# A change to a kernel

A Trainium2 kernel in raw Bass. Each change is traced through the code before it is run; then its result is given, and at the end why.

## The inputs

From the reference program:

~~~python
D_MODEL = 1024
BATCH = 1
SEQ = 512
DEPTH = 1
N_HEADS = 16
HEAD_DIM = 64
N_KV = 4
HPG = N_HEADS // N_KV
ATTN_DIM = N_HEADS * HEAD_DIM
KV_DIM = N_KV * HEAD_DIM
CMP_BLOCK = 32
CMP_STRIDE = 16
CMP_HIDDEN = 256
SEL_BLOCK = 64
N_SEL = 16
WINDOW = 512
Q_BLOCK = 128
FORCE_BONUS = 1e4
LRU_WIDTH = 1024
LRU_BLOCKS = 16
LRU_BW = LRU_WIDTH // LRU_BLOCKS
CONV_W = 4
LRU_C = 8.0
D_FF = -(-8 * D_MODEL // 768) * 256
IN_DIM = ATTN_DIM + 6 * KV_DIM + 3 * N_HEADS + 2 * LRU_WIDTH + 2 * D_MODEL
EPS = 1e-6
DEPTH_2 = 2
GRID_W = 64
ROPE_THETA = 10000.0
NEG_INF = -1e30
N_GROUPS = 4
GROUP_WIDTH = D_MODEL // N_GROUPS
MIX_WIDTH = N_GROUPS * GROUP_WIDTH
D_FF_2 = 256 * ((8 * D_MODEL // 3 + 255) // 256)
NA_HEAD_DIM = 64
NA_HEADS = GROUP_WIDTH // NA_HEAD_DIM
NA_KH = 8
NA_KW = 16
MLA_HEADS = 4
MLA_V = GROUP_WIDTH // MLA_HEADS
MLA_NOPE = 64
MLA_ROPE = 32
MLA_Q_RANK = D_MODEL // 4
MLA_KV_RANK = D_MODEL // 8
DIFF_HEADS = 4
DIFF_V = GROUP_WIDTH // DIFF_HEADS
def setup_inputs(seed=0):
    out = dict(first_inputs(seed))
    for name, value in second_inputs(seed + 1).items():
        if name != "x":
            out[name + "_2"] = value
    return out
def setup_inputs(seed=0):
    import zlib
    import numpy as np
    out = dict(_drawn_inputs(seed))
    spreads = {}
    factors = {'norm1_g': 4.44,
     'q_norm_g': 8.0,
     'k_norm_g': 8.0,
     'cmp_pos_k': 8.0,
     'cmp_b1_k': 8.0,
     'cmp_b2_k': 8.0,
     'cmp_b1_v': 6.263,
     'cmp_b2_v': 3.48,
     'lru_ba': 8.0,
     'lru_bi': 8.0,
     'norm2_g': 3.509,
     'na_q_norm_2': 4.889,
     'na_k_norm_2': 4.862,
     'mla_q_lat_norm_2': 4.467,
     'mla_q_norm_2': 5.121,
     'mla_k_norm_2': 4.423,
     'diff_q_norm_2': 5.297,
     'diff_k_norm_2': 7.058,
     'diff_subln_2': 2.979,
     'gqa_q_norm_2': 6.218,
     'gqa_k_norm_2': 5.61,
     'ffn2_norm_2': 2.892,
     't5_bias_2': 3.555,
     'na_rpb_2': 4.652}
    for name, (base, spread) in spreads.items():
        noise = np.random.default_rng([zlib.crc32(name.encode()), seed]).standard_normal(out[name].shape)
        drawn = base * np.exp(spread * noise) if base else spread * noise
        out[name] = __import__('jax').numpy.asarray(drawn.astype(out[name].dtype))
    for name, factor in factors.items():
        out[name] = (out[name] * factor).astype(out[name].dtype)
    return out
~~~

## The kernel

This version passes the check below. Parts that the changes do not touch are left out, as marked.

~~~python
from contextlib import ExitStack
import math
import numpy as np
import concourse.bass as bass
from concourse import mybir
F32 = mybir.dt.float32
F32R = mybir.dt.float32r
ACT = mybir.ActivationFunctionType
ALU = mybir.AluOpType
AX = mybir.AxisListType
P = 128
T = 512
TB = T // P
D = 1024
KC = D // P
F = 2816
FC = F // P
EPS = 1e-6
RING = 4
AHEAD = 3
UNIT = KC * P
NH, NG, HPG, HD = 16, 4, 4, 64
ATT = NH * HD
KV = NG * HD
CMP_L, CMP_S, CMP_H = 32, 16, 256
NCMP = T // CMP_S - 1
LRU = 1024
O_KV = ATT
O_GATE = O_KV + 6 * KV
O_LRUX = O_GATE + 3 * NH
O_LRUG = O_LRUX + LRU
O_MERGE = O_LRUG + LRU
IN1 = O_MERGE + 2 * D
CONV = 4
LAYERS = 2
GRID = 64
ROWS = T // GRID
GW = 256
O_A, O_B = 0, 768
O_C = O_B + 256 + 128 + 32
O_D = O_C + 768
IN2 = O_D + 512
MQ, MKV, MN, MR = 256, 128, 64, 32
MD = MN + MR
BUCKETS, MAXDIST = 32, 128
BIG = 1e30
class Signal:
    def __init__(self, sem):
        self.sem, self.total, self.base = sem, 0, 0
    def up(self, times=1, by=1):
        self.total += times * by
        return self.sem, by
    def at(self, n):
        return self.sem, n + self.base
    def all(self):
        return self.sem, self.total
class Kernel:
    pass
def vector_rows():
    rows, at = {}, [0, 0]
    def add(t, name, n):
# ... lines 62 to 161 left out
def plan_weights(k, w):
    plan = []
    def unit(*loads):
        plan.append(list(loads))
    def block(m, kc0, kc, col, cols):
        unit((lambda s: s[:, 0:kc * cols].rearrange("p (c m) -> p c m", c=kc), m[:, kc0:kc0 + kc, col:col + cols]))
    def halves(m, col_a, col_b):
        def view(h):
            return lambda s: s.rearrange("p (c m) -> p c m", c=KC)[:, :, 64 * h:64 * h + 64]
        unit((view(0), m[:, :, col_a:col_a + 64]), (view(1), m[:, :, col_b:col_b + 64]))
# ... lines 172 to 188 left out
    for name in ("cmp_w1_k", "cmp_w1_v"):
        w1 = w[name][0].rearrange("l d f -> (l d) f").rearrange("(j p) f -> p j f", p=P)
        for j in range(0, 16, 4):
            unit((lambda s: s.rearrange("p (j f) -> p j f", j=4), w1[:, j:j + 4, :]))
    for c in range(KC):
        block(m, 0, KC, O_LRUX + c * P, P)
        block(m, 0, KC, O_LRUG + c * P, P)
    wa, wl, wo = (rows_by_chunk(w[n][0]) for n in ("w_o_attn", "w_o_lru", "w_out"))
    for j in range(KC):
        block(m, 0, KC, O_MERGE + j * P, P)
        block(m, 0, KC, O_MERGE + D + j * P, P)
        block(wa, 0, KC, j * P, P)
        block(wl, 0, KC, j * P, P)
    for j in range(KC):
        block(wo, 0, KC, j * P, P)
    ffn(w["w_gate"][0], w["w_up"][0], w["w_down"][0])
    for l in range(LAYERS):
        ffn(w["ffn1_w_gate_2"][l], w["ffn1_w_up_2"][l], w["ffn1_w_down_2"][l])
        m2 = rows_by_chunk(w["w_in_2"][l])
        for c in range(4):
            block(m2, 0, KC, O_A + c * P, P)
        for c in range(3):
            block(m2, 0, KC, O_B + c * P, P)
        for c in range(4):
            block(m2, 0, KC, O_C + c * P, P)
        for j in range(2):
            halves(m2, O_D + j * HD, O_D + (2 + j) * HD)
        block(m2, 0, KC, O_D + 256, P)
        for c in (4, 5):
            block(m2, 0, KC, O_A + c * P, P)
        block(m2, 0, KC, O_B + 384 - 64, 96)
        for c in (4, 5):
            block(m2, 0, KC, O_C + c * P, P)
        block(m2, 0, KC, O_D + 384, P)
        block(rows_by_chunk(w["mla_w_uq_2"][l]), 0, 2, 0, 4 * MD)
        block(rows_by_chunk(w["mla_w_ukv_2"][l]), 0, 1, 0, 4 * P)
        wo2 = rows_by_chunk(w["w_out_2"][l])
        for j in range(KC):
            block(wo2, 0, KC, j * P, P)
        ffn(w["ffn2_w_gate_2"][l], w["ffn2_w_up_2"][l], w["ffn2_w_down_2"][l])
    return plan
def plan_landings(k, plan):
    k.landed_need, k.entries, k.load_next = [], list(plan), 0
    landed = [0] * RING
    for entry in plan:
        for loads in ([len(entry)] if isinstance(entry, list) else [1] * (2 * FC)):
            slot = len(k.landed_need) % RING
            landed[slot] += 16 * loads
            k.landed_need.append(landed[slot])
    k.units = len(k.landed_need)
def load_weights(k, upto):
    @k.block.sync
    def _(sp):
        while k.entries and k.load_next < upto:
            entry, n = k.entries.pop(0), k.load_next
# ... lines 244 to 250 stand in the diff
                continue
# ... lines 252 to 258 stand in the diff
            k.load_next += 2 * FC
def act_split(k, act, n, shift=0):
    slot = n % RING
    act.wait_ge(k.raw_landed[slot], shift * 4 + k.landed_need[n])
    if n >= RING:
        act.wait_ge(k.units_done.sem, shift + (n - RING + 1))
    k.nc.scalar.copy(k.whi[:, slot, :], k.raw[:, slot, :]).then_inc(k.hi_split.sem, 1)
# ... lines 266 to 272 stand in the diff
        act_split(k, act, k.act_next)
        k.act_next += 1
def dve_splits(k, dve, n):
    while k.dve_next <= min(n, k.units - 1):
        dve_split(k, dve, k.dve_next)
        k.dve_next += 1
def products(k, out, slot, kcs, cols, col0, hi, lo, start=True, stop=True, stride=None, before=None):
    mm, stride = k.nc.tensor.matmul, stride or cols
    for kc in range(kcs):
        if before is not None:
            before(kc)
        a = kc * stride + col0
        whi, wlo = k.whi[:, slot, a:a + cols], k.wlo[:, slot, a:a + cols]
        mm(out, whi, hi(kc), start=start and kc == 0, stop=False)
        mm(out, wlo, hi(kc), start=False, stop=False)
        last = mm(out, whi, lo(kc), start=False, stop=stop and kc == kcs - 1)
    return last
def stage(k):
    for s in k.signals:
        s.base = s.total
def handover(k, pe_waits=True):
    k.phase += 1
    n = k.phase
    done = {"tensor": k.pe_finished.sem, "scalar": k.act_finished.sem, "vector": k.dve_finished.sem,
            "gpsimd": k.pool_finished.sem}
    @k.block.tensor
    def _(pe):
        pe.drain().then_inc(k.pe_finished.sem, 1)
        for other in ("scalar", "vector", "gpsimd") if pe_waits else ():
            pe.wait_ge(done[other], n)
    @k.block.scalar
    def _(act):
        act.drain().then_inc(k.act_finished.sem, 1)
        for other in ("tensor", "vector", "gpsimd"):
            act.wait_ge(done[other], n)
    @k.block.vector
    def _(dve):
        dve.drain().then_inc(k.dve_finished.sem, 1)
        for other in ("tensor", "scalar", "gpsimd"):
            dve.wait_ge(done[other], n)
# ... lines 313 to 318 left out
def update(k, make, write, written, gain, units=0):
    nc = k.nc
    stage(k)
    n0, per = k.unit, units // KC
# ... lines 323 to 337 left out
    def _(act):
        for j in range(KC):
            act_splits(k, act, n0 + (j + 1) * per - 1 + AHEAD)
# ... lines 341 to 351 left out
    def _(dve):
        def low(j):
            dve.wait_ge(*k.h_hi.at(j + 1))
            nc.vector.scalar_tensor_tensor(out=k.hlo[:, j, :], in0=k.xT[:, j, :], scalar=gain[:, j:j + 1],
                                           in1=k.hhi[:, j, :].bitcast(F32), op0=ALU.mult, op1=ALU.subtract)\
                .then_inc(*k.h_lo.up())
        for j in range(KC):
            dve_splits(k, dve, n0 + (j + 1) * per - 1 + AHEAD)
# ... lines 360 to 366 left out
    k.unit += units
def add_product(k, hi, lo, kcs, scale, ready):
    nc, n0, c0, per = k.nc, k.unit, k.chunk, len(kcs)
    sem, total = ready.all()
    def make(pe, j):
# ... lines 372 to 375 left out
        for u, kc in enumerate(kcs):
            n = n0 + j * per + u
            pe.wait_ge(k.lo_split.sem, n + 1)
            products(k, k.bank[(c0 + j) % 4][:, :], n % RING, kc, P, 0, lambda c, at=at: hi(at + c),
                     lambda c, at=at: lo(at + c), start=u == 0, stop=u == per - 1,
                     before=None if j else lambda c, at=at: input_ready(at + c)).then_inc(k.units_done.sem, 1)
            at += kc
    def write(dve, j):
        dve.wait_ge(k.units_done.sem, n0 + (j + 1) * per)
# ... lines 385 to 388 left out
def ffn(k, scale, gain):
    nc = k.nc
    stage(k)
    with ExitStack() as mem:
        def sb(name, shape, dt=F32):
            return mem.enter_context(nc.sbuf_tensor(k.name(name), shape, dt))
        uhi, ulo = sb("uhi", [P, FC, T], F32R), sb("ulo", [P, FC, T], F32R)
        gate, up, th = sb("gate", [P, 2, T]), sb("up", [P, 2, T]), sb("th", [P, 2, T])
        n0, c0, loops = k.unit, k.chunk, FC // 2
        bank = [k.bank[(c0 + u) % 4] for u in range(4)]
        @k.block.tensor
        def _(pe):
            pe.wait_ge(*k.h_lo.all())
            with pe.Fori(0, loops) as i:
                for u in range(4):
                    pe.wait_ge(k.lo_split.sem, i * 4 + (n0 + u + 1))
                    pe.wait_ge(k.acc_read.sem, i * 4 + (c0 + u - 3))
                    products(k, bank[u][:, :], (n0 + u) % RING, KC, P, 0, lambda c: k.hhi[:, c, :],
                             lambda c: k.hlo[:, c, :]).then_inc(k.units_done.sem, 1)
        @k.block.scalar
        def _(act):
            act_splits(k, act, n0 + AHEAD - 1)
            with act.Fori(0, loops) as i:
                for e in range(2):
                    for u in (2 * e, 2 * e + 1):
                        act_split(k, act, n0 + u + AHEAD, i * 4)
# ... lines 415 to 418 left out
                    nc.scalar.copy(uhi[:, bass.ds(i * 2 + e, 1), :], gate[:, e:e + 1, :])\
# ... lines 420 to 422 left out
        def _(dve):
            dve.wait_ge(*k.rinv_ready.all())
            dve_splits(k, dve, n0 + AHEAD - 1)
            with dve.Fori(0, loops) as i:
                for e in range(2):
                    u = 2 * e
                    dve_split(k, dve, n0 + u + AHEAD, i * 4)
                    dve.wait_ge(k.units_done.sem, i * 4 + (n0 + u + 1))
                    nc.vector.tensor_tensor(gate[:, e, :], bank[u][:, :], k.rinv[:, :], ALU.mult)\
                        .then_inc(k.acc_read.sem, 1)
                    dve_split(k, dve, n0 + u + 1 + AHEAD, i * 4)
                    dve.wait_ge(k.units_done.sem, i * 4 + (n0 + u + 2))
# ... lines 435 to 444 left out
                    nc.vector.tensor_tensor(ulo[:, bass.ds(i * 2 + e, 1), :], gate[:, e:e + 1, :],
                                            uhi[:, bass.ds(i * 2 + e, 1), :].bitcast(F32), ALU.subtract)\
                        .then_inc(*k.u_lo.up(loops))
            k.dve_next += 2 * FC
        k.unit += 2 * FC
# ... lines 450 to 453 left out
def project(k, chunks, into, heads, norms=None):
    nc = k.nc
    stage(k)
    n0, c0 = k.unit, k.chunk
# ... lines 458 to 468 left out
    def _(pe):
        pe.wait_ge(*k.h_lo.all())
        for c in range(n + 1):
            if c < n:
                rows = chunks[c]["rows"]
                pe.wait_ge(k.lo_split.sem, n0 + c + 1)
                if c0 + c >= 4:
                    pe.wait_ge(k.acc_read.sem, c0 + c - 3)
                products(k, bank(c)[0:rows, :], (n0 + c) % RING, KC, rows, 0, lambda j: k.hhi[:, j, :],
                         lambda j: k.hlo[:, j, :]).then_inc(k.units_done.sem, 1)
# ... lines 479 to 499 left out
    def _(act):
        for c in range(n + 1):
            act_splits(k, act, n0 + min(c, n - 1) + AHEAD)
            if c < n:
# ... lines 504 to 511 left out
                if "blocks" in ch:
                    both, hi, _, _ = ch["blocks"]
                    act.wait_ge(*k.both_ready.at(blocked.index(c) + 1))
                    nc.scalar.copy(hi, both).then_inc(*k.dup_hi.up())
                if "gather" in ch:
                    act.wait_ge(k.acc_read.sem, c0 + c + 1)
                    for out, src in ch["gather"]:
                        last = nc.scalar.copy(out, src)
# ... lines 520 to 522 left out
            if c == scaled:
# ... lines 524 to 527 left out
                nc.scalar.copy(rhi[0:heads, :], rn[0:heads, :]).then_inc(*k.rn_split.up())
            for i in beside(c):
                if "reorder" in items[i]:
                    act.wait_ge(*k.xn_done.at(i + 1))
                    nc.scalar.copy(*items[i]["reorder"]).then_inc(*k.reordered.up())
    @k.block.vector
    def _(dve):
# ... lines 535 to 546 left out
        def low(c):
            both, hi, lo, _ = chunks[c]["blocks"]
            dve.wait_ge(*k.dup_hi.at(blocked.index(c) + 1))
            nc.vector.tensor_tensor(lo, both, hi.bitcast(F32), ALU.subtract).then_inc(*k.dup_lo.up())
        for c in range(n + 1):
            dve_splits(k, dve, n0 + min(c, n - 1) + AHEAD)
            if c < n:
# ... lines 554 to 558 left out
                dve.wait_ge(k.units_done.sem, n0 + c + 1)
# ... lines 560 to 565 left out
            if c == scaled:
# ... lines 567 to 569 left out
                nc.vector.tensor_tensor(rlo[0:heads, :], rn[0:heads, :], rhi[0:heads, :].bitcast(F32), ALU.subtract)\
# ... lines 571 to 576 left out
    k.unit += n
# ... lines 578 to 594 left out
def copy_tiles(k, act, chunk):
    for b in range(0, len(chunk["turn"]), 4):
# ... lines 597 to 603 left out
        k.nc.scalar.copy(chunk["tiles"][:, b:b + 4], src).then_inc(k.tiles_copied.sem, 1)
def head_scales(k, rn, rhi, rlo, heads):
# ... lines 606 to 619 left out
    def _(act):
        act.wait_ge(*inverted)
        nc.scalar.copy(rhi[0:heads, :], rn[0:heads, :]).then_inc(*k.rn_split.up())
    high = k.rn_split.all()
    @k.block.vector
    def _(dve):
        dve.wait_ge(*high)
        nc.vector.tensor_tensor(rlo[0:heads, :], rn[0:heads, :], rhi[0:heads, :].bitcast(F32), ALU.subtract)\
            .then_inc(*k.rn_ready.up())
def normalize(k, items, back, rhi, rlo, heads, tmp=None):
# ... lines 630 to 653 left out
    def _(act):
        for i in range(n):
            it = items[i]
            if "split" in it:
                act.wait_ge(*k.xn_done.at(i + 1))
                nc.scalar.copy(it["split"][0], it["out"]).then_inc(*k.lat_hi.up())
    @k.block.vector
    def _(dve):
# ... lines 662 to 672 left out
        for i in range(n):
# ... lines 674 to 688 left out
            if "split" in it:
                s = splits.index(i)
                dve.wait_ge(*k.lat_hi.at(s + 1))
                nc.vector.tensor_tensor(it["split"][1], it["out"], it["split"][0].bitcast(F32), ALU.subtract)\
# ... lines 693 to 704 left out
def attention(k, groups, mem, builds=(), bias_ready=None, ready=None, splits=None):
    nc = k.nc
    stage(k)
    sb = lambda name, shape: mem.enter_context(nc.sbuf_tensor(k.name(name), shape, F32))
# ... lines 709 to 756 left out
    def _(act):
        todo = list(builds)
        for t in range(n + 1):
# ... lines 760 to 771 left out
            if t >= 1:
# ... lines 773 to 776 left out
                nc.scalar.copy(probT[:, v % 3, 0:width[v]], k.bank[4 + v % 2][:, 0:width[v]])\
# ... lines 778 to 894 left out
def first_block(k, w):
    nc = k.nc
    with ExitStack() as block_mem:
        def sb(name, shape, dt=F32, mem=block_mem, side=None):
            return mem.enter_context(nc.sbuf_tensor(k.name(name), shape, dt, side=side))
        with ExitStack() as att_mem:
# ... lines 901 to 907 left out
            q_mem = att_mem.enter_context(ExitStack())
            with ExitStack() as scale_mem:
# ... lines 910 to 913 left out
                with ExitStack() as dup_mem:
                    dhi = [sb(f"dhi{b}", [P, CMP_S, 32, NG], F32R, dup_mem) for b in range(2)]
                    dlo = [sb(f"dlo{b}", [P, CMP_S, 32, NG], F32R, dup_mem) for b in range(2)]
                    with ExitStack() as mem:
                        first_projection(k, mem, otok, kT, vals, gates, dhi, dlo, back, scales)
                        handover(k)
                    with ExitStack() as mem:
# ... lines 921 to 923 left out
                cmp_mem = ExitStack()
# ... lines 925 to 934 left out
            with ExitStack() as mem:
# ... lines 936 to 946 left out
def first_projection(k, mem, otok, kT, vals, gates, dhi, dlo, back, scales):
    nc = k.nc
    sb = lambda name, shape: mem.enter_context(nc.sbuf_tensor(k.name(name), shape, F32))
# ... lines 950 to 991 left out
def causal_attention(k, mem, q, kT, vals, gates, otok):
    nc = k.nc
    sb = lambda name, shape: mem.enter_context(nc.sbuf_tensor(k.name(name), shape, F32))
# ... lines 995 to 1012 left out
def turn_split(k, tok, hi, lo):
# ... lines 1014 to 1025 left out
    def _(act):
        for c in range(KC):
            act.wait_ge(*k.side_turned.at(c + 1))
            nc.scalar.copy(hi[:, c, :], k.bank[c % 4][:, :]).then_inc(*k.side_hi.up())
    @k.block.vector
    def _(dve):
        for c in range(KC):
            dve.wait_ge(*k.side_hi.at(c + 1))
            nc.vector.tensor_tensor(lo[:, c, :], k.bank[c % 4][:, :], hi[:, c, :].bitcast(F32), ALU.subtract)\
# ... lines 1035 to 1039 left out
def compress(k, w, mem, dhi, dlo, kcmp, vcmp, gates):
    nc = k.nc
    sb = lambda name, shape, dt=F32: mem.enter_context(nc.sbuf_tensor(k.name(name), shape, dt))
# ... lines 1043 to 1048 left out
    n0 = k.unit
# ... lines 1050 to 1066 left out
    def _(pe):
# ... lines 1068 to 1073 left out
        for b in range(2):
            for j in range(16):
                n = n0 + 4 * b + j // 4
                if j % 4 == 0:
                    pe.wait_ge(k.lo_split.sem, n + 1)
                v = 2 * j // CMP_S
                tokens = lambda t: t[:, j, v:v + NCMP, :].rearrange("p n g -> p (n g)")
                at, slot = (j % 4) * CMP_H, n % RING
                out, whi, wlo = k.bank[b][0:cols, 0:CMP_H], k.whi[:, slot, at:at + CMP_H], k.wlo[:, slot, at:at + CMP_H]
                nc.tensor.matmul(out, tokens(dhi[b]), whi, start=j == 0, stop=False)
                nc.tensor.matmul(out, tokens(dhi[b]), wlo, start=False, stop=False)
                last = nc.tensor.matmul(out, tokens(dlo[b]), whi, start=False, stop=False)
                if j % 4 == 3:
                    last.then_inc(k.units_done.sem, 1)
# ... lines 1088 to 1108 left out
    def _(act):
        act_splits(k, act, n0 + 3 + AHEAD)
        nc.scalar.activation(gates[:, :, :], gates[:, :, :], ACT.Tanh, scale=0.5).then_inc(*k.gate_tanh.up())
        act_splits(k, act, n0 + 4 + AHEAD)
        on_act(act, 0)
        on_act_tanh(act, 0)
        act_splits(k, act, n0 + 7 + AHEAD)
        act.wait_ge(*k.hid_turned.at(1))
        nc.scalar.copy(hidT[:, :, :], k.bank[2][:, 0:2 * P].rearrange("p (f c) -> p f c", f=2))\
# ... lines 1118 to 1124 left out
        for f in range(2):
            src = k.bank[3][:, f * P:f * P + cols].rearrange("p (n g) -> p g n", g=NG)
            for h in range(HPG):
                last = nc.scalar.copy(rep[:, f, :, h, 0:NCMP], src)
# ... lines 1129 to 1133 left out
    def _(dve):
        dve_splits(k, dve, n0 + 3 + AHEAD)
        dve.wait_ge(*k.gate_tanh.at(1))
        nc.vector.tensor_scalar(gates[:, :, :], gates[:, :, :], 0.5, 0.5, ALU.mult, ALU.add)
        dve_splits(k, dve, n0 + 4 + AHEAD)
        for b in range(2):
            if b == 1:
                dve_splits(k, dve, n0 + 7 + AHEAD)
# ... lines 1142 to 1160 left out
    k.unit += 8
def compressed_attention(k, mem, q, kcmp, vcmp, gates, otok, bias, mask):
    nc = k.nc
    sb = lambda name, shape: mem.enter_context(nc.sbuf_tensor(k.name(name), shape, F32))
# ... lines 1165 to 1196 left out
    def _(act):
# ... lines 1198 to 1201 left out
        for t in range(TB):
# ... lines 1203 to 1207 left out
            nc.scalar.copy(pT[:, t % 2, :], k.bank[4 + t % 2][:, :]).then_inc(*k.cp_copied.up())
            act.wait_ge(*k.co_done.at(t + 1))
            for e in range(2):
                last = nc.scalar.copy(otok[:, t, e * T:(e + 1) * T], k.bank[6 + e][:, :])
            last.then_inc(*k.co_copied.up())
    @k.block.vector
    def _(dve):
# ... lines 1215 to 1218 left out
        def subtract_minima(t):
# ... lines 1220 to 1227 left out
            nc.vector.tensor_tensor(st, st, spread(low[:, e, :], 32), ALU.subtract).then_inc(*k.cs_ready.up())
# ... lines 1229 to 1242 left out
def recurrence(k, w, lhi, llo):
    nc = k.nc
    with ExitStack() as mem:
        sb = lambda name, shape, dt=F32: mem.enter_context(nc.sbuf_tensor(k.name(name), shape, dt))
# ... lines 1247 to 1250 left out
        half, sp, e = sb("half", [P, 2, KC]), sb("sp", [P, 7, KC]), sb("sse", [P, KC])
        lam, cw, cb = vector(k, "lru_lambda"), vector(k, "conv_w"), vector(k, "conv_b")
        n0, c0 = k.unit, k.chunk
# ... lines 1254 to 1269 left out
        def _(pe):
            pe.wait_ge(*k.h_lo.all())
            def unit(c, e):
                n = n0 + 2 * c + e
                pe.wait_ge(k.lo_split.sem, n + 1)
                pe.wait_ge(k.acc_read.sem, c0 + 2 * c + e - 3)
                products(k, bank(c, e)[:, :], n % RING, KC, P, 0, lambda j: k.hhi[:, j, :],
                         lambda j: k.hlo[:, j, :]).then_inc(k.units_done.sem, 1)
# ... lines 1278 to 1286 left out
            for c in range(KC + 1):
                if c < KC:
                    unit(c, 0)
                if c >= 1:
                    gates(c - 1)
                if c < KC:
                    unit(c, 1)
        @k.block.scalar
        def _(act):
            act.wait_ge(*k.sp_ready.at(2))
            nc.scalar.activation(e[:, :], sp[:, 1, :], ACT.Exp, scale=-1.0).then_inc(*k.sp_exp.up())
            for c in range(KC + 1):
                act_splits(k, act, n0 + 2 * min(c, KC - 1) + 1 + AHEAD)
                if c >= 1:
# ... lines 1301 to 1310 left out
                    nc.scalar.activation(av[:, :], th[:, :], ACT.Exp, scale=sp[:, 6, b:b + 1], bias=sp[:, 6, b:b + 1])\
                        .then_inc(*k.lru_exp.up())
                    act.wait_ge(*k.lru_exp.at(b + 1))
                    nc.scalar.activation(th[:, :], th[:, :], ACT.Tanh, scale=sp[:, 5, b:b + 1], bias=sp[:, 5, b:b + 1])\
# ... lines 1315 to 1319 left out
                if c >= 1:
                    act.wait_ge(*k.lru_out.at(c))
                    nc.scalar.copy(lhi[:, c - 1, :], hv[:, :]).then_inc(*k.side_hi.up())
        @k.block.vector
        def _(dve):
# ... lines 1325 to 1327 left out
            nc.vector.tensor_scalar(sp[:, 0, :], lam[:, 0:KC], -1.0, None, ALU.mult).then_inc(*k.sp_ready.up())
            dve.wait_ge(*k.sp_ready.at(1))
            nc.vector.tensor_tensor(sp[:, 1, :], sp[:, 0, :], lam[:, 0:KC], ALU.max).then_inc(*k.sp_ready.up())
# ... lines 1331 to 1333 left out
            link(nc.vector.tensor_scalar(sp[:, 2, :], e[:, :], 2.0, None, ALU.add))
            link(nc.vector.reciprocal(sp[:, 2, :], sp[:, 2, :]))
            link(nc.vector.tensor_tensor(sp[:, 2, :], sp[:, 2, :], e[:, :], ALU.mult))
            link(nc.vector.tensor_tensor(sp[:, 3, :], sp[:, 2, :], sp[:, 2, :], ALU.mult))
            link(nc.vector.tensor_scalar(sp[:, 4, :], sp[:, 3, :], 1.0 / 19, None, ALU.mult))
            for m in range(17, 2, -2):
                link(nc.vector.scalar_tensor_tensor(out=sp[:, 4, :], in0=sp[:, 4, :], scalar=1.0 / m, in1=sp[:, 3, :],
                                                    op0=ALU.add, op1=ALU.mult))
            link(nc.vector.scalar_tensor_tensor(out=sp[:, 4, :], in0=sp[:, 4, :], scalar=1.0, in1=sp[:, 2, :],
                                                op0=ALU.add, op1=ALU.mult))
            link(nc.vector.tensor_scalar(sp[:, 0, :], sp[:, 0, :], 0.0, 2.0, ALU.max, ALU.mult))
            nc.vector.scalar_tensor_tensor(out=sp[:, 5, :], in0=sp[:, 4, :], scalar=4.0, in1=sp[:, 0, :], op0=ALU.mult,
                                           op1=ALU.add).then_inc(*k.sp_ready.up())
            dve.wait_ge(*k.sp_ready.at(3))
            nc.vector.tensor_scalar(sp[:, 6, :], sp[:, 5, :], -2.0, None, ALU.mult).then_inc(*k.sp_ready.up())
            link(nc.vector.memset(xb[:, 0:CONV - 1], 0.0))
            for c in range(KC + 1):
                dve_splits(k, dve, n0 + 2 * min(c, KC - 1) + 1 + AHEAD)
                if c < KC:
                    f, x, y = c % 2, xb, xc[:, c % 2, :]
                    dve.wait_ge(k.units_done.sem, n0 + 2 * c + 1)
# ... lines 1355 to 1365 left out
                    dve.wait_ge(k.units_done.sem, n0 + 2 * c + 2)
                    nc.vector.tensor_tensor(gt[:, f, :], bank(c, 1)[:, :], k.rinv[:, :], ALU.mult)\
                        .then_inc(k.acc_read.sem, 1)
                if c >= 1:
# ... lines 1370 to 1385 left out
                    nc.vector.tensor_tensor(llo[:, b, :], hv[:, :], lhi[:, b, :].bitcast(F32), ALU.subtract)\
# ... lines 1387 to 1389 left out
        k.unit += 2 * KC
        k.chunk += 2 * KC
        handover(k)
def merge(k, ahi, alo, lhi, llo):
    nc = k.nc
    with ExitStack() as mem:
        sb = lambda name, shape, dt=F32: mem.enter_context(nc.sbuf_tensor(k.name(name), shape, dt))
        mhi, mlo, g = sb("mhi", [P, KC, T], F32R), sb("mlo", [P, KC, T], F32R), sb("mg", [P, 2, T])
        n0, c0 = k.unit, k.chunk
# ... lines 1399 to 1401 left out
        def _(pe):
            for j in range(KC):
                for e, (hi, lo) in enumerate(sides):
                    n = 4 * j + e
                    pe.wait_ge(k.lo_split.sem, n0 + n + 1)
                    pe.wait_ge(k.acc_read.sem, c0 + n - 3)
                    products(k, bank(e)[:, :], (n0 + n) % RING, KC, P, 0, lambda c: hi[:, c, :],
                             lambda c: lo[:, c, :]).then_inc(k.units_done.sem, 1)
        @k.block.scalar
        def _(act):
            for j in range(KC):
                for e in range(2):
                    act_splits(k, act, n0 + 4 * j + e + AHEAD)
                    act.wait_ge(k.acc_read.sem, c0 + 4 * j + e + 1)
                    nc.scalar.activation(g[:, e, :], g[:, e, :], ACT.Tanh, scale=0.5).then_inc(*k.merge_tanh.up())
                act_splits(k, act, n0 + 4 * j + 3 + AHEAD)
                act.wait_ge(*k.merge_sum.at(j + 1))
                nc.scalar.copy(mhi[:, j, :], g[:, 0, :]).then_inc(*k.side_hi.up())
        @k.block.vector
        def _(dve):
            for j in range(KC):
                for e in range(2):
                    dve_splits(k, dve, n0 + 4 * j + e + AHEAD)
                    if j >= 1 and e == 0:
                        dve.wait_ge(*k.side_lo.at(j))
                    dve.wait_ge(k.units_done.sem, n0 + 4 * j + e + 1)
                    nc.vector.tensor_tensor(g[:, e, :], bank(e)[:, :], k.rinv[:, :], ALU.mult)\
                        .then_inc(k.acc_read.sem, 1)
                for e in range(2):
                    dve_splits(k, dve, n0 + 4 * j + 2 + e + AHEAD)
                    dve.wait_ge(k.units_done.sem, n0 + 4 * j + 2 + e + 1)
# ... lines 1433 to 1438 left out
                nc.vector.tensor_tensor(mlo[:, j, :], g[:, 0, :], mhi[:, j, :].bitcast(F32), ALU.subtract)\
                    .then_inc(*k.side_lo.up())
        k.unit += 4 * KC
# ... lines 1442 to 1445 left out
def mix(k, w, l):
    nc = k.nc
    stage(k)
    with ExitStack() as out_mem:
        def sb(name, shape, dt=F32, mem=out_mem, side=None):
            return mem.enter_context(nc.sbuf_tensor(k.name(name), shape, dt, side=side))
        with ExitStack() as qk, ExitStack() as kr_mem:
# ... lines 1453 to 1458 left out
            with ExitStack() as mem:
                msb = lambda name, shape, dt=F32: sb(name, shape, dt, mem)
                raw = msb("raws", [P, 9, T])
# ... lines 1462 to 1485 left out
                with ExitStack() as vm:
# ... lines 1487 to 1499 left out
                    chunks = [dict(rows=P, dest=raw[:, c, :], norm=c) for c in range(2)]
                    chunks += [dict(rows=P, dest=kA[:, c, :], norm=2 + c) for c in range(2)]
                    chunks += [dict(rows=P, dest=raw[:, 6 + c, :], norm=11 + c) for c in range(3)]
                    chunks += [dict(rows=P, dest=raw[:, 2 + c, :], norm=4 + c) for c in range(2)]
                    chunks += [dict(rows=P, dest=kC[:, c, :], norm=6 + c) for c in range(2)]
                    chunks += [dict(rows=P, dest=raw[:, 4 + c, :], norm=8 + c) for c in range(2)]
# ... lines 1506 to 1509 left out
                    for c in range(2):
                        by_tile = qA[:, c, :].rearrange("p (b r j) -> p r b j", b=4, r=ROWS)[:, 7::-1, 3::-1, 15::-1]
                        items.append(dict(norm=c, rows=P, src=raw[:, c, :], out=raw[:, c, :], gain=gain[:, 0:1],
                                          reorder=(by_tile, raw[:, c, :].rearrange("p (r b j) -> p r b j", b=4, r=ROWS))))
                    items += [dict(norm=2 + c, rows=P, src=kA[:, c, :], out=kA[:, c, :], gain=one("na_k_norm_2"))
                              for c in range(2)]
                    items += [dict(norm=4 + c, rows=P, src=raw[:, 2 + c, :], out=qC[:, c, T - 1::-1], gain=gain[:, 1:2])
                              for c in range(2)]
                    items += [dict(norm=6 + c, rows=P, src=kC[:, c, :], out=kC[:, c, :], gain=one("diff_k_norm_2"))
                              for c in range(2)]
                    project(k, chunks, into, NORM2_HEADS, (items, back, scales))
                    handover(k)
                with ExitStack() as tm:
                    tmp = sb("ntmp", [P, 4, T], F32, tm)
                    rope = (rot, cos, sin)
                    lat = [("mla_q_lat_norm_2", 2 * l), ("mla_q_lat_norm_2", 2 * l + 1), ("mla_kv_lat_norm_2", l)]
                    items = [dict(norm=11 + c, rows=P, src=raw[:, 6 + c, :], out=raw[:, 6 + c, :],
                                  gain=vector(k, *lat[c])[:, 0:1], split=(k.hhi[:, c, :], k.hlo[:, c, :]))
                             for c in range(3)]
                    items += [dict(norm=8 + c, rows=P, src=raw[:, 4 + c, :], out=qD[:, c, T - 1::-1], gain=gain[:, 2:3],
                                   rope=rope) for c in range(2)]
                    items += [dict(norm=10, rows=P, src=kD[:, :], out=kD[:, :], gain=one("gqa_k_norm_2"), rope=rope)]
                    normalize(k, items, back, *scales[1:], NORM2_HEADS, tmp)
                    diff_lambda(k, lam, l)
                    handover(k)
            qB, kB = qsb("qB", [P, 4, T]), qsb("kB", [P, 4, T])
            latent_heads(k, w, l, kr, qB, kB, vB, gain)
            handover(k)
            kr_mem.close()
            ytok = sb("ytok", [P, TB, D], side="right")
            with ExitStack() as mem:
                mixers(k, mem, l, (qA, kA, vA), (qB, kB, vB), (qC, kC, vC), (qD, kD, vD), lam, ytok)
                handover(k)
        yhi, ylo = sb("yhi", [P, KC, T], F32R), sb("ylo", [P, KC, T], F32R)
        group_norms(k, l, ytok, yhi, ylo)
        update(k, *add_product(k, lambda c: yhi[:, c, :], lambda c: ylo[:, c, :], [KC], 1.0, k.side_lo),
               vector(k, "ffn2_norm_2", KC * l), units=KC)
        handover(k, pe_waits=False)
def mixers(k, mem, l, near, latent, diff, shared, lam, ytok):
    nc = k.nc
    (qA, kA, vA), (qB, kB, vB), (qC, kC, vC), (qD, kD, vD) = near, latent, diff, shared
    bias = mem.enter_context(nc.sbuf_tensor(k.name("nabias"), [P, 4, 3, 256], F32))
    t5, wide, mask = bias_views(k, ytok)
    slot = [[k.hhi[:, 4 * s + i, :] for i in range(4)] for s in range(2)]
    apart = [[t[:, i, :] for i in range(4)] for t in (qB, kB)]
    user = list(range(0, 32, 4)) + list(range(32, 80, 8))
    ends = user[1:] + [80]
    load_weights(k, k.unit + RING)
    stage(k)
    @k.block.sync
    def _(sp):
        for done in (k.pe_finished, k.act_finished, k.dve_finished, k.pool_finished):
            sp.wait_ge(done.sem, k.phase)
        sp.wait_ge(k.tables_out, 32)
        sp.dma_start(mask, k.consts["namask"]).then_inc(*k.offsets_landed.up(by=16))
        for a in range(8):
            src = bass.AP(k.na_dram.tensor, (l * 60 + a) * 64, [[1, 16], [15 * 64, 4], [1, T]])
            sp.dma_start(wide[16 * a:16 * a + 16, :, :, :].rearrange("p h r j -> p h (r j)"), src)\
                .then_inc(*k.offsets_landed.up(by=16))
    loaded = k.offsets_landed.all()
    @k.block.gpsimd
    def _(pool):
        pool.wait_ge(*loaded)
        for h in range(4):
            for o in range(3):
                nc.gpsimd.tensor_tensor(bias[:, h, o, :].rearrange("p (r j) -> p r j", j=32),
                                        wide[:, h, :, 16 - 8 * o:48 - 8 * o],
                                        mask[:, o, :].rearrange("p (r j) -> p r j", j=32), ALU.add)\
                    .then_inc(*k.na_ready.up())
    na_ready = k.na_ready.all()
    ready, landed = {user[h]: k.latent_split.at(h + 1) for h in range(4)}, {}
    @k.block.sync
    def _(sp):
        def stack(u, tile, moves):
            for r, rows, src in moves:
                sp.dma_start(slot[u % 2][tile][r:r + rows].bitcast(F32), src).then_inc(k.stacked[u % 2], 16)
                k.slot_loads[u % 2] += 16
        for u in range(4, 14):
            part, v = (0, u - 4) if u < 8 else (1, u - 8) if u < 12 else (2, u - 12)
            sp.wait_ge(*k.parted.at((1 + v // 2) if u < 8 else (3 + v // 2) if u < 12 else 6))
            sp.wait_ge(*k.qk_done.at(ends[u - 2]))
            hi, lo, khi, klo = apart[(v // 2) % 2]
            if u < 8:
                r = 64 * (v % 2)
                stack(u, 0, [(0, 64, hi[r:r + 64]), (64, 64, lo[r:r + 64])])
                stack(u, 1, [(0, 64, khi[r:r + 64]), (64, 64, khi[r:r + 64])])
                stack(u, 2, [(0, 64, klo[r:r + 64]), (64, 64, klo[r:r + 64])])
            elif u < 12:
                for m in range(2):
                    r = 64 * (v % 2) + 32 * m
# ... lines 1600 to 1607 left out
            landed[u] = ready[user[u]] = (k.stacked[u % 2], k.slot_loads[u % 2])
    def splits(dve, t):
        def latent_head(h):
            hi, lo, khi, klo = (x[0:MD] for x in slot[h % 2])
# ... lines 1612 to 1614 left out
            nc.vector.tensor_tensor(lo, qB[0:MD, h, :], hi.bitcast(F32), ALU.subtract)
            nc.vector.tensor_tensor(klo, kB[0:MD, h, :], khi.bitcast(F32), ALU.subtract).then_inc(*k.latent_split.up())
        def part(pairs):
# ... lines 1618 to 1621 left out
            for src, hi, lo in pairs:
                last = nc.vector.tensor_tensor(lo.bitcast(F32R), src, hi, ALU.subtract)
# ... lines 1624 to 1633 left out
        if t in (20, 28):
            c = (t - 20) // 8
            for u in (4 + 2 * c, 5 + 2 * c):
                dve.wait_ge(*landed[u])
            part([(qC[:, c, :], *apart[c][0:2]), (kC[:, c, :], *apart[c][2:4])])
        if t == 43:
            for u in (8, 9):
                dve.wait_ge(*landed[u])
            part([(qD[:, j, :], *apart[0][2 * j:2 * j + 2]) for j in range(2)])
        if t == 50:
            for u in (10, 11):
                dve.wait_ge(*landed[u])
            part([(kD[:, :], *apart[1][0:2])])
    groups = []
    for h in range(4):
        qhi, qlo, khi, klo = (x[0:MD] for x in slot[h % 2])
# ... lines 1650 to 1653 left out
    for h in range(4):
        heads = []
        for u in range(TB):
            cb = 3 - u
            start = min(max(16 * cb - 8, 0), GRID - 32)
            keys = [slot[h % 2][i].rearrange("p (r j) -> p r j", j=GRID)[:, :, start:start + 32] for i in (1, 2)]
            heads.append(dict(pairs=[(slot[h % 2][0][:, u * P:(u + 1) * P], key) for key in keys], width=256,
# ... lines 1661 to 1663 left out
    for h in range(4):
        for m in range(2):
            q, key = slot[h % 2][2 * m:2 * m + 2]
# ... lines 1667 to 1671 left out
    for v in range(2):
        for j in range(2):
            h, keys = 2 * v + j, slot[v][2:4]
            groups.append(dict(steps=[dict(pairs=[(slot[v][j][:, u * P:(u + 1) * P], key) for key in keys], width=T,
# ... lines 1676 to 1680 left out
def diff_lambda(k, lam, l):
# ... lines 1682 to 1696 left out
    def _(dve):
        dve.wait_ge(*done)
        nc.vector.tensor_tensor(s(4), s(3), s(2), ALU.subtract).then_inc(*k.lam_dot.up())
# ... lines 1700 to 1711 left out
def latent_heads(k, w, l, kr, qB, kB, vB, gain):
    nc = k.nc
    with ExitStack() as mem:
        sb = lambda name, shape, dt=F32: mem.enter_context(nc.sbuf_tensor(k.name(name), shape, dt))
# ... lines 1716 to 1720 left out
        n0, c0 = k.unit, k.chunk
# ... lines 1722 to 1737 left out
        def _(pe):
            pe.wait_ge(*k.lat_lo.all())
            for e, (kcs, cols, first) in enumerate(((2, MD, 0), (1, P, 2))):
                pe.wait_ge(k.lo_split.sem, n0 + e + 1)
                for h in range(4):
                    pe.wait_ge(k.acc_read.sem, c0 + 4 * e + h - 3)
                    products(k, bank(h)[0:cols, :], (n0 + e) % RING, kcs, cols, h * cols,
                             lambda c: k.hhi[:, first + c, :], lambda c: k.hlo[:, first + c, :], stride=4 * cols)\
                        .then_inc(*k.lat_done.up())
            pe.drain().then_inc(k.units_done.sem, 2)
# ... lines 1748 to 1755 left out
        def _(act):
# ... lines 1757 to 1763 left out
            act_splits(k, act, n0 + 1 + AHEAD)
# ... lines 1765 to 1767 left out
        def _(dve):
# ... lines 1769 to 1778 left out
            dve_splits(k, dve, n0 + 1 + AHEAD)
        k.unit += 2
# ... lines 1781 to 1792 left out
def group_norms(k, l, ytok, yhi, ylo):
    nc = k.nc
    stage(k)
    with ExitStack() as mem:
        sb = lambda name, shape: mem.enter_context(nc.sbuf_tensor(k.name(name), shape, F32))
# ... lines 1798 to 1803 left out
        def _(act):
# ... lines 1805 to 1811 left out
            for c in range(KC):
# ... lines 1813 to 1821 left out
                nc.scalar.copy(yhi[:, c, :], yf[:, c % 2, :]).then_inc(*k.side_hi.up())
        @k.block.vector
        def _(dve):
# ... lines 1825 to 1844 left out
            for c in range(KC):
                dve.wait_ge(*k.side_hi.at(c + 1))
                nc.vector.tensor_tensor(ylo[:, c, :], yf[:, c % 2, :], yhi[:, c, :].bitcast(F32), ALU.subtract)\
# ... lines 1848 to 1876 left out
def store_x(k, out):
    nc = k.nc
    handover(k)
    load_weights(k, k.units)
    with ExitStack() as mem:
        xtok = mem.enter_context(nc.sbuf_tensor("xout", [P, TB, D], F32))
# ... lines 1883 to 1893 left out
        def _(act):
            for i in range(2 * TB):
                act.wait_ge(*k.x_turned.at(i + 1))
                nc.scalar.copy(xtok[:, i // 2, (i % 2) * T:(i % 2 + 1) * T], k.bank[i % 4][:, :])\
                    .then_inc(*k.x_copied.up())
        @k.block.sync
        def _(sp):
            for b in range(TB):
                sp.wait_ge(*k.x_copied.at(2 * b + 2))
                sp.dma_start(out[0, b * P:(b + 1) * P, :], xtok[:, b, :]).then_inc(k.x_stored, 16)
            sp.wait_ge(k.x_stored, 16 * TB)
SIGNALS = """hi_split lo_split units_done acc_read pe_finished act_finished dve_finished pool_finished x_new x_turned x_copied h_hi
h_lo sq_ready sq_used ssum_done std_ready rinv_ready tanh_ready silu_ready u_ready u_hi u_lo vec_zeroed vec_turned vec_ready
t5_done t5_ready stage_landed both_ready dup_hi dup_lo gathered tiles_turned tiles_copied rn_ready rn_split xn_done spread_done rope_cos
rot_done rope_sin rope_out reordered lat_hi lat_lo lat_done kr_copied small_ready q_zero na_ready qk_done exp_done p_turned pt_copied
pv_done o_read o_added factor_used low_done scale_ready bias_ready hid_done hid_turned hidT_ready rep_zero rep_ready cmp_zero gate_tanh z_ready
hid_ready gelu_act gelu_dve gelu_link cmp_k cmp_v kraw_ready ksq_ready kroot_ready kinv_ready cs_done cs_biased
cs_ready cexp_done cp_ready cp_turned cp_copied co_done co_copied cs_link side_turned side_hi side_lo wg_zero xc_ready
lru_gates lru_tanh lru_exp lru_root lru_out lru_link sp_ready sp_exp merge_tanh merge_sum parted part_hi latent_split offsets_landed y_sq y_sums y_ms y_root y_link
y_normed yf_ready lam_dot lam_exp""".split()
def build(nc, w, consts, out):
    with ExitStack() as ctx:
        sb = lambda n, shape, dt=F32: ctx.enter_context(nc.sbuf_tensor(n, shape, dt))
        sem = lambda n: ctx.enter_context(nc.semaphore(n))
        k = Kernel()
        k.nc, k.consts = nc, consts
        k.signals = [Signal(sem(n)) for n in SIGNALS]
        (k.hi_split, k.lo_split, k.units_done, k.acc_read, k.pe_finished, k.act_finished, k.dve_finished,
         k.pool_finished, k.x_new, k.x_turned, k.x_copied, k.h_hi, k.h_lo, k.sq_ready, k.sq_used, k.ssum_done, k.std_ready,
         k.rinv_ready, k.tanh_ready, k.silu_ready, k.u_ready, k.u_hi, k.u_lo, k.vec_zeroed, k.vec_turned, k.vec_ready,
         k.t5_done, k.t5_ready, k.stage_landed, k.both_ready, k.dup_hi, k.dup_lo, k.gathered, k.tiles_turned, k.tiles_copied,
         k.rn_ready, k.rn_split, k.xn_done, k.spread_done, k.rope_cos, k.rot_done, k.rope_sin, k.rope_out, k.reordered, k.lat_hi,
         k.lat_lo, k.lat_done, k.kr_copied, k.small_ready, k.q_zero, k.na_ready, k.qk_done, k.exp_done, k.p_turned, k.pt_copied, k.pv_done,
         k.o_read, k.o_added, k.factor_used, k.low_done, k.scale_ready, k.bias_ready, k.hid_done, k.hid_turned, k.hidT_ready, k.rep_zero, k.rep_ready, k.cmp_zero,
         k.gate_tanh, k.z_ready, k.hid_ready, k.gelu_act, k.gelu_dve, k.gelu_link, k.cmp_k, k.cmp_v,
         k.kraw_ready, k.ksq_ready, k.kroot_ready, k.kinv_ready, k.cs_done, k.cs_biased, k.cs_ready, k.cexp_done,
         k.cp_ready, k.cp_turned, k.cp_copied, k.co_done, k.co_copied, k.cs_link, k.side_turned, k.side_hi, k.side_lo,
         k.wg_zero, k.xc_ready, k.lru_gates, k.lru_tanh, k.lru_exp, k.lru_root, k.lru_out, k.lru_link, k.sp_ready, k.sp_exp,
         k.merge_tanh, k.merge_sum, k.parted, k.part_hi, k.latent_split, k.offsets_landed, k.y_sq, k.y_sums, k.y_ms, k.y_root, k.y_link, k.y_normed, k.yf_ready, k.lam_dot,
         k.lam_exp) = k.signals
        k.unit = k.chunk = k.act_next = k.dve_next = k.phase = k.turns = k.copies = k.names = 0
        def name(n):
            k.names += 1
            return f"{n}_{k.names}"
        k.name = name
        k.raw_landed = [sem(f"raw_landed{i}") for i in range(RING)]
        k.stacked, k.slot_loads = [sem(f"stacked{i}") for i in range(2)], [0, 0]
        k.x_landed, k.vec_landed, k.tables_out, k.x_stored = (sem(n) for n in ("x_landed", "vec_landed", "tables_out",
                                                                               "x_stored"))
# ... lines 1943 to 1950 stand in the diff
        k.t5_dram, k.na_dram = nc.dram_tensor("t5_by_distance", [4, 1024], F32).ap(), \
            nc.dram_tensor("na_by_offset", [LAYERS * 60 + 1, 64], F32).ap()
        k.block = ctx.enter_context(nc.Block())
        k.plan = plan_weights(k, w)
        k.rows, _ = vector_rows()
        with ExitStack() as mem:
            k.vecrows = mem.enter_context(nc.sbuf_tensor("vecrows", [P, 2, P], F32))
            k.t5 = mem.enter_context(nc.sbuf_tensor("t5", [BUCKETS, 4], F32))
            k.onehot = mem.enter_context(nc.sbuf_tensor("onehot", [BUCKETS, 1024], F32))
            k.t5row = mem.enter_context(nc.sbuf_tensor("t5row", [4, 1024], F32))
            rpb = mem.enter_context(nc.sbuf_tensor("rpb", [LAYERS * 60, 31], F32))
            pad = mem.enter_context(nc.sbuf_tensor("rpbpad", [LAYERS * 60 + 1, 64], F32))
            xtok = mem.enter_context(nc.sbuf_tensor("xtok", [P, TB, D], F32))
            load_tables(k, w, rpb, pad, xtok)
            load_x(k, xtok)
        first_block(k, w)
        ffn(k, 1.0, vector(k, "ffn1_norm_2"))
        for l in range(LAYERS):
            ffn(k, 0.5, vector(k, "mix_norm_2", KC * l))
            mix(k, w, l)
            ffn(k, 0.5, None)
            renorm(k, l)
        store_x(k, out)
def load_tables(k, w, rpb, pad, xtok):
    nc = k.nc
    @k.block.vector
    def _(dve):
        nc.vector.memset(k.vecrows[:, :, :], 0.0).then_inc(*k.vec_zeroed.up())
        nc.vector.memset(pad[:, :], 0.0).then_inc(*k.small_ready.up())
        nc.vector.memset(k.eps[:, :], EPS)
    loads = []
    for n, (t, at) in k.rows.items():
        src = w[n]
        flat = src.rearrange(" ".join("abcd"[:len(src.shape)]) + " -> (" + " ".join("abcd"[:len(src.shape)]) + ")")
        total = flat.shape[0]
        if n in REPEATED:
            size = REPEATED[n]
            rows = total // size
            loads.append((k.vecrows[at:at + rows, t, :].rearrange("r (a b) -> r a b", b=size),
# ... lines 1990 to 2008 left out
    def _(sp):
        for b in range(TB):
            sp.dma_start(xtok[:, b, :], w["x"][0, b * P:(b + 1) * P, :]).then_inc(k.x_landed, 16)
        sp.wait_ge(*k.vec_zeroed.at(1))
        for dst, src in loads[1::2]:
            sp.dma_start(dst, src).then_inc(k.vec_landed, 16)
# ... lines 2015 to 2046 left out
~~~

## The check

Each version is built for the chip and then run in the instruction-level simulator with its race detector on. The run must end, and the outputs must be finite and agree with the reference within bounds. A version can fail by a data race, a semaphore race, a deadlock, NaN or inf, wrong values, a read of memory that it has not written, or a refusal by the build. The simulator fills memory that was never written with NaN and refuses most reads of bytes that still belong to an earlier tile.

## Change 1, to the kernel above

~~~diff
--- before.py
+++ after.py
@@ -244,7 +244,7 @@
             if isinstance(entry, list):
                 slot = n % RING
                 if n >= RING:
-                    sp.wait_ge(k.lo_split.sem, n - RING + 1)
+                    sp.wait_ge(k.units_done.sem, n - RING + 1)
                 for view, src in entry:
                     sp.dma_start(view(k.raw[:, slot, :]), src).then_inc(k.raw_landed[slot], 16)
                 k.load_next += 1
@@ -252,7 +252,7 @@
             with sp.Fori(0, FC // 2) as i:
                 for u in range(RING):
                     slot = (n + u) % RING
-                    sp.wait_ge(k.lo_split.sem, i * RING + (n + u - RING + 1))
+                    sp.wait_ge(k.units_done.sem, i * RING + (n + u - RING + 1))
                     src = entry[u % 2][:, :, bass.ds(i * (2 * P) + (u // 2) * P, P)]
                     sp.dma_start(k.raw[:, slot, :].rearrange("p (c m) -> p c m", c=KC), src)\
                       .then_inc(k.raw_landed[slot], 16)
@@ -266,7 +266,8 @@
 def dve_split(k, dve, n, shift=0):
     slot = n % RING
     dve.wait_ge(k.hi_split.sem, shift + (n + 1))
-    k.nc.vector.tensor_tensor(k.wlo[:, slot, :], k.raw[:, slot, :], k.whi[:, slot, :].bitcast(F32), ALU.subtract)\
+    k.nc.vector.tensor_tensor(k.wlo[:, slot, :], k.raw[:, slot, :], k.whi[:, slot, :].bitcast(F32),
+                              ALU.subtract)\
         .then_inc(k.lo_split.sem, 1)
 def act_splits(k, act, n):
     while k.act_next <= min(n, k.units - 1):
@@ -1943,8 +1944,10 @@
         k.bank = [ctx.enter_context(nc.psum_tensor(f"bank{i}", [P, T], F32)) for i in range(8)]
         k.xT = sb("xT", [P, KC, T])
         k.hhi, k.hlo = sb("hhi", [P, KC, T], F32R), sb("hlo", [P, KC, T], F32R)
-        k.raw = sb("raw", [P, RING, UNIT])
-        k.whi, k.wlo = sb("whi", [P, RING, UNIT], F32R), sb("wlo", [P, RING, UNIT], F32R)
+        k.whi = sb("whi", [P, RING, UNIT], F32R)
+        with ExitStack() as alias:
+            k.raw = alias.enter_context(nc.sbuf_tensor("raw", [P, RING, UNIT], F32))
+        k.wlo = sb("wlo", [P, RING, UNIT], F32R)
         k.rinv, k.std, k.sq = sb("rinv", [P, T]), sb("std", [P, T]), sb("sq", [P, 2, T])
         k.ident, k.ones, k.mean64 = sb("ident", [P, P]), sb("ones", [P, P]), sb("mean64", [P, P])
         k.vec, k.eps = sb("vec", [P, 2, P]), sb("eps", [P, 1])
~~~

### Trace

1. The hunks in order.
   - `load_weights`, list branch: the SP wait before the DMA into `k.raw[:, slot, :]` moves from `lo_split >= n-3` to `units_done >= n-3`.
   - `load_weights`, `Fori` branch: the same swap, with threshold `i*4 + (n+u-3)`.
   - `dve_split`: a line break only.
   - `build`: `whi` is allocated first. `raw` is allocated inside `with ExitStack() as alias`, which closes at once. `wlo` is allocated after it. All three are [128, 4, 1024] of 4-byte elements, 16 KiB per partition.

2. Allocation. `raw` leaves its context before `wlo` is taken, and the two have the same size. Memory released on exit is what `wlo` receives next, so slot s of `raw` and slot s of `wlo` are the same 4 KiB in each partition: slot 0 at offset 0, slot 3 at offset 12288. The footprint shrinks by 16 KiB, so space is no question. `k.raw` is used after its context closed. The access patterns still name a real address and range, and the only tensor given those bytes afterwards that the diff shows is `wlo`, which lives until the end of `build`.

3. The split in place. Is `raw` still whole when DVE overwrites it? For unit 0, ACT waits on `raw_landed[0]` and runs `nc.scalar.copy(k.whi[:, slot, :], k.raw[:, slot, :])`, which increments `hi_split` on completion. DVE waits for `hi_split >= 1`, then computes `raw - whi` into `wlo`. ACT's read is therefore complete before the write. Input and output cover exactly the same elements in the same order. It is a `tensor_tensor` on 4-byte data, which the Trainium skill's VectorE page limits to the 1x mode, with no second port writing half a tensor ahead; its warning concerns shifted overlap in the 2x_2P modes. Each element is read before its own result lands, and nothing reads `raw` for that unit afterwards on the printed lines. Closed.

4. The DMA against PE's reads of `wlo`. The old wait on `lo_split` would let unit 4's DMA land in slot 0 while PE still reads `wlo` of unit 0. The new wait covers this: unit 4 waits for `units_done >= 1`, unit 5 for 2, unit 7 for 4. `products` puts that increment on the last matmul of the unit, which reads `whi`, while the last read of `wlo` is the matmul in front of it. The Trainium skill's TensorE page states that matmuls start and complete in program order, so the increment covers it. In `compress` the increment sits on the last matmul of each group of four `j`. In `latent_heads` it is `pe.drain().then_inc(k.units_done.sem, 2)`, after both units. All counts are one per unit.

5. The DMA against ACT and DVE. PE waits for `lo_split >= n+1` before unit n, and DVE's split of n waits on ACT's. So `units_done >= n+1` carries both earlier accesses of that slot along. The old WAR protection survives through PE.

6. The `Fori` branch. With `FC = 22` there are 11 trips. For a start n, trip 0 waits for n-3, n-2, n-1, n. Trip 5 waits for n+17 to n+20, and trip 10 for n+37 to n+40. The DMA there is unit n+43 at the latest, which needs unit n+39 finished: 43 - 4 = 39. The slot is `(n+u) % 4` because each trip advances by 4. The count agrees.

7. Does the wait close a cycle with ACT? `act_split` already has `act.wait_ge(k.units_done.sem, shift + (n - RING + 1))`, the same threshold for the same unit. In an ffn trip, ACT splits unit n0+u+3 and needs `units_done >= n0+u`, that is, unit n0+u-1. PE can finish that unit from splits made earlier. ACT's progress thus needs no more finished units than before; only the DMA starts later. DVE follows `hi_split` alone. Closed.

8. Does the wait close a cycle through the SP queue? A blocked load holds the DMAs queued behind it, now until unit n-4 is multiplied rather than split. In `mixers`, `load_weights(k, k.unit + RING)` reaches unit k.unit+3, which waits for `units_done >= k.unit`; all those units belong to earlier phases. The stacking DMAs behind it are free to go. In `store_x`, `load_weights(k, k.units)` needs only preceding units, and the output DMAs come after it. Any other calls of `load_weights` would be in lines left out, so their limits cannot be checked here. No printed call gives a cycle.

9. Partial units. The 96-column block fills 768 of 1024 columns, yet ACT and DVE process the whole slot. The remaining columns now hold the previous unit's low parts rather than its raw weights. They are finite, they are ordered by step 5, and PE does not read them: for `kcs = 8` and `cols = 96`, `products` stops at column 768. For the first four units no printed line changes which columns are written first.

10. Semaphores. `units_done` gains SP as a waiter and no new incrementer. For `raw_landed[slot]`, two DMAs of successive units on a slot are never in flight together, because unit n-4 has been split and multiplied before unit n is issued. DMAs of one unit are awaited as a whole through `landed_need`. No intermediate count is met early.

11. Weighing. The riskiest new access is the DMA into bytes that PE reads as `wlo`. `sp.wait_ge(k.units_done.sem, n - RING + 1)` closes it, and the `hi_split` wait closes the in-place subtraction. What remains is an SP queue order in lines not shown, a hang if anything, and the use of a closed allocation. The forecast is that the version passes.

Verdict before the run: it passes the check (chance of passing: 83 in 100).

### Result

The version read memory that it had not written, or went out of bounds.

~~~text
RuntimeError: Attempt to read data for sbuf tensor raw (id: 10) accessed memory that's potentially conflicting with
  - wlo (line 1917, 
~~~

## Why change 1 failed

Another version passed the same check. Against the failing version (the hunks that bear on the fault; 3 others are left out):

~~~diff
--- before.py
+++ after.py
@@ -242,32 +243,31 @@
         while k.entries and k.load_next < upto:
             entry, n = k.entries.pop(0), k.load_next
             if isinstance(entry, list):
-                slot = n % RING
-                if n >= RING:
-                    sp.wait_ge(k.units_done.sem, n - RING + 1)
+                slot = n % LAND
+                if n >= LAND:
+                    sp.wait_ge(k.lo_split.sem, n - LAND + 1)
                 for view, src in entry:
                     sp.dma_start(view(k.raw[:, slot, :]), src).then_inc(k.raw_landed[slot], 16)
                 k.load_next += 1
                 continue
             with sp.Fori(0, FC // 2) as i:
                 for u in range(RING):
-                    slot = (n + u) % RING
-                    sp.wait_ge(k.units_done.sem, i * RING + (n + u - RING + 1))
+                    slot = (n + u) % LAND
+                    sp.wait_ge(k.lo_split.sem, i * RING + (n + u - LAND + 1))
                     src = entry[u % 2][:, :, bass.ds(i * (2 * P) + (u // 2) * P, P)]
                     sp.dma_start(k.raw[:, slot, :].rearrange("p (c m) -> p c m", c=KC), src)\
                       .then_inc(k.raw_landed[slot], 16)
             k.load_next += 2 * FC
 def act_split(k, act, n, shift=0):
     slot = n % RING
-    act.wait_ge(k.raw_landed[slot], shift * 4 + k.landed_need[n])
+    act.wait_ge(k.raw_landed[n % LAND], shift * (16 // LAND) + k.landed_need[n])
     if n >= RING:
         act.wait_ge(k.units_done.sem, shift + (n - RING + 1))
-    k.nc.scalar.copy(k.whi[:, slot, :], k.raw[:, slot, :]).then_inc(k.hi_split.sem, 1)
+    k.nc.scalar.copy(k.whi[:, slot, :], k.raw[:, n % LAND, :]).then_inc(k.hi_split.sem, 1)
 def dve_split(k, dve, n, shift=0):
     slot = n % RING
     dve.wait_ge(k.hi_split.sem, shift + (n + 1))
-    k.nc.vector.tensor_tensor(k.wlo[:, slot, :], k.raw[:, slot, :], k.whi[:, slot, :].bitcast(F32),
-                              ALU.subtract)\
+    k.nc.vector.tensor_tensor(k.wlo[:, slot, :], k.raw[:, n % LAND, :], k.whi[:, slot, :].bitcast(F32), ALU.subtract)\
         .then_inc(k.lo_split.sem, 1)
 def act_splits(k, act, n):
     while k.act_next <= min(n, k.units - 1):
@@ -1937,17 +1937,15 @@
             k.names += 1
             return f"{n}_{k.names}"
         k.name = name
-        k.raw_landed = [sem(f"raw_landed{i}") for i in range(RING)]
+        k.raw_landed = [sem(f"raw_landed{i}") for i in range(LAND)]
         k.stacked, k.slot_loads = [sem(f"stacked{i}") for i in range(2)], [0, 0]
         k.x_landed, k.vec_landed, k.tables_out, k.x_stored = (sem(n) for n in ("x_landed", "vec_landed", "tables_out",
                                                                                "x_stored"))
         k.bank = [ctx.enter_context(nc.psum_tensor(f"bank{i}", [P, T], F32)) for i in range(8)]
         k.xT = sb("xT", [P, KC, T])
         k.hhi, k.hlo = sb("hhi", [P, KC, T], F32R), sb("hlo", [P, KC, T], F32R)
-        k.whi = sb("whi", [P, RING, UNIT], F32R)
-        with ExitStack() as alias:
-            k.raw = alias.enter_context(nc.sbuf_tensor("raw", [P, RING, UNIT], F32))
-        k.wlo = sb("wlo", [P, RING, UNIT], F32R)
+        k.raw = sb("raw", [P, LAND, UNIT])
+        k.whi, k.wlo = sb("whi", [P, RING, UNIT], F32R), sb("wlo", [P, RING, UNIT], F32R)
         k.rinv, k.std, k.sq = sb("rinv", [P, T]), sb("std", [P, T]), sb("sq", [P, 2, T])
         k.ident, k.ones, k.mean64 = sb("ident", [P, P]), sb("ones", [P, P]), sb("mean64", [P, P])
         k.vec, k.eps = sb("vec", [P, 2, P]), sb("eps", [P, 1])
~~~

`k.raw` was taken with `alias.enter_context(nc.sbuf_tensor("raw", [P, RING, UNIT], F32))`, and the `alias` context closed at once. The next line took `wlo` with the same 16 KiB per partition, and the message says their memory conflicts. The kernel still loads weights into `k.raw[:, slot, :]`. `act_split` then reads it, and `dve_split` reads it while writing `wlo`. The refused read is likely one of these; the message names the tensors, not the instruction.

The check's text refuses a read of bytes that still belong to an earlier tile; the message shows the same objection where the other tensor, `wlo`, is the later one. The order that the waits give did not prevent it.

The repair allocates `k.raw = sb("raw", [P, LAND, UNIT])` for the life of the build. The value of `LAND` is in a hunk left out; if it is 2, raw, whi and wlo need 8 + 16 + 16 = 40 KiB, against 32 aliased. The loads wait on `lo_split` again, which is enough because raw no longer shares bytes with `wlo`. This cures the shared ownership.

On a chip, not run, the printed waits order DMA, ACT, DVE, PE and the next DMA, and the subtraction overlaps its input exactly. The reported fault therefore looks like the checker's objection only.

The trace in hindsight. The forecast went wrong at steps 2 and 9. Step 2 found that `raw` and `wlo` share bytes, then settled the matter with "The access patterns still name a real address and range". That assumed that a real address is enough for a read. The checker also refuses a read of bytes that a later tensor holds, as the message shows, and the code sets this up: `alias` ends, `wlo` is allocated on the same bytes, `dve_split` writes `wlo` there, and where a partial unit loads only part of a slot, the remaining columns, which step 9 saw to hold low parts, are then read through `k.raw`.

Steps 3 to 5 tested order, which does not answer a question of ownership. Their findings stand: `hi_split` precedes the overwrite, and `units_done` covers the reads by PE. The counts of step 6 hold too: the last trip waits for n+37 to n+40, and unit n+43 needs unit n+39 finished.

Step 11 listed "the use of a closed allocation" as remaining but still ranked the DMA into `wlo` as the riskiest access. A possible hang through unseen loads was raised there too; the passing version returns the load waits to `lo_split`.

To carry over. When a change lets a tensor's context close and allocates another tensor over it, check every later read through the old name against the checker's ownership rule, separately from whether semaphores order the accesses.
